# A change to a kernel

A Trainium2 kernel in raw Bass. Each change is traced through the code before it is run; then its result is given, and at the end why.

## The inputs

From the reference program:

~~~python
D_MODEL = 2048
BATCH = 1
SEQ = 256
DEPTH = 1
HEAD_DIM = 64
N_Q_HEADS = 16
N_KV_HEADS = 4
ATTN_WIDTH = N_Q_HEADS * HEAD_DIM
KV_WIDTH = N_KV_HEADS * HEAD_DIM
WINDOW = 128
BLOCK = 128
RWKV_HEAD = 64
N_RWKV_HEADS = 16
RWKV_WIDTH = N_RWKV_HEADS * RWKV_HEAD
DECAY_LORA = 64
AAA_LORA = 64
MV_LORA = 32
GATE_LORA = 160
RWKV_GN_EPS = 64e-5
ATTN_COLS = ATTN_WIDTH + 2 * KV_WIDTH
SHIFT_WIDTH = 3 * RWKV_WIDTH + DECAY_LORA + AAA_LORA + GATE_LORA
IN_WIDTH = ATTN_COLS + SHIFT_WIDTH + 2 * D_MODEL
N_GROUPS = 4
EXPERTS_PER_GROUP = 8
N_EXPERTS = N_GROUPS * EXPERTS_PER_GROUP
TOP_K = 2
EXPERT_HIDDEN = D_MODEL // 4
MOE_BLOCK = 128
NORM_EPS = 1e-5
kernel_name = "hybrid_swa_rwkv7_hmoe"
~~~

The reference program's inputs, by name, type and shape:

~~~text
x: float32 [1, 256, 2048]
attn_norm_w: float32 [1, 2048]
w_in: float32 [1, 2048, 8992]
shift_mix: float32 [1, 3360]
attn_sinks: float32 [1, 16]
rwkv_w0: float32 [1, 1024]
rwkv_w_up: float32 [1, 64, 1024]
rwkv_a0: float32 [1, 1024]
rwkv_a_up: float32 [1, 64, 1024]
rwkv_g_up: float32 [1, 160, 1024]
rwkv_k_k: float32 [1, 1024]
rwkv_k_a: float32 [1, 1024]
rwkv_r_k: float32 [1, 16, 64]
rwkv_ln_w: float32 [1, 1024]
rwkv_ln_b: float32 [1, 1024]
vres_down: float32 [0, 2048, 32]
vres_mix: float32 [0, 32]
vres_up: float32 [0, 32, 1024]
vres_v0: float32 [0, 1024]
w_branch_a: float32 [1, 1024, 2048]
w_branch_b: float32 [1, 1024, 2048]
w_out: float32 [1, 2048, 2048]
ffn_norm_w: float32 [1, 2048]
router_group_w: float32 [1, 2048, 4]
router_group_b: float32 [1, 4]
router_expert_w: float32 [1, 2048, 32]
router_expert_b: float32 [1, 32]
expert_w_gate: float32 [1, 32, 2048, 512]
expert_w_up: float32 [1, 32, 2048, 512]
expert_w_down: float32 [1, 32, 512, 2048]
final_norm_w: float32 [2048]
~~~

## The kernel

This version passes the check below. Parts that the changes do not touch are left out, as marked.

~~~python
import concourse.bass as bass
from concourse import mybir
from contextlib import ExitStack
F32 = mybir.dt.float32
F32R = mybir.dt.float32r
I32 = mybir.dt.int32
ALU = mybir.AluOpType
ACT = mybir.ActivationFunctionType
AX = mybir.AxisListType
P = 128
TOK = 256
TT = TOK // P
# ... lines 13 to 22 left out
NEXP, NGRP, EPG = 32, 4, 8
HID = 512
GE = 4
CAP = 32
GROUPS = NEXP // GE
# ... lines 28 to 48 left out
CONST_COLS = (("ident", 128), ("ones", 128), ("tri", 256), ("upper", 128), ("blk", 128), ("mU", 64), ("mUi", 64),
# ... lines 50 to 55 left out
NCONST = _at
def constants():
# ... lines 58 to 66 left out
    put("ident", p == c)
# ... lines 68 to 87 left out
class Steps:
    def __init__(self, sem):
        self.sem, self.n, self.base = sem, 0, 0
    def on(self, ins):
        ins.then_inc(self.sem, 1)
        self.n += 1
# ... lines 94 to 101 left out
def hybrid_layer(nc, a, out):
    with ExitStack() as ctx:
# ... lines 104 to 106 left out
        def S(name):
            if name not in sems:
                sems[name] = ctx.enter_context(nc.semaphore(name))
            return sems[name]
        ring = sb("ring", [P, RING, SLOT])
        cst = sb("cst", [P, NCONST])
# ... lines 113 to 121 left out
        rstd = sb("rstd", [P, 6])
# ... lines 123 to 130 left out
        ps = ctx.enter_context(nc.psum_tensor("ps", [P, 8, 512], F32))
# ... lines 132 to 147 left out
        def C(name, n=None, at=0):
            w = dict(CONST_COLS)[name]
            return cst[:, CC[name] + at:CC[name] + at + (n or w)]
# ... lines 151 to 154 left out
        def A(at, n):
            return arena[:, at:at + n]
# ... lines 157 to 161 left out
        hT = A(HT, 4096).rearrange("p (k t) -> p k t", k=KT)
        zT = A(ZB, 6144).rearrange("p (c t) -> p c t", c=24)
        lz = A(LZ0, 768).rearrange("p (c t) -> p c t", c=3)
        wua, g1w, g2w, w0row = (A(LW0 + 1024 * i, 1024) for i in range(4))
        attnT = A(AT0, 2048).rearrange("p (c t) -> p c t", c=8)
        yT = zT[:, 16:24, :]
        def U(i, n=1):
            return A(T0 + 1024 * i, 1024 * n)
        x_sb = U(4, 4).rearrange("p (a d) -> p a d", a=TT)
        x_raw = A(ZB, 4096).rearrange("p (a d) -> p a d", a=TT)
# ... lines 172 to 175 left out
        kTa = A(T0 + 6144, 512).rearrange("p (c t) -> p c t", c=2)
        vA = A(T0 + 6656, 512).rearrange("p (a c) -> p a c", a=TT)
        gates = [[A(8192 + 1024 * (2 * b + g), 1024).rearrange("p (a n) -> p a n", a=TT) for g in range(2)] for b in range(2)]
        hfn = A(8192, 4096).rearrange("p (a d) -> p a d", a=TT)
        fout = A(0, 4096).rearrange("p (a d) -> p a d", a=TT)
        hfT = A(8192, 4096).rearrange("p (k t) -> p k t", k=KT)
        rw = U(14)[:, 0:576].rearrange("p (k n) -> p k n", k=KT)
        junk3 = A(20480, 512)
        sspart = rs[:, 1100:1108]
        XS = A(25344, 2048).rearrange("p (k s) -> p k s", k=KT)
        YS = A(27392, 512)
        GC, UC = A(27904, 512), A(28416, 512)
        OH = A(28928, 256)
        OHW = A(29184, 256)
        CTB = A(29440, 256)
        SGT = A(29696, 128)
        HIDT = A(29824, 128)
        FW = A(30464, 2048)
        fSG, fHID, fHT = A(4096, 1024), A(5120, 1024), A(6144, 1024)
        fhT = A(0, 4096).rearrange("p (k t) -> p k t", k=KT)
# ... lines 196 to 255 left out
        def place(n):
            p = n % 4
            if p % 2 == (p > 1):
                return A(12288 if p else 0, EW)
            return ring[:, 2:4, :].rearrange("p s n -> p (s n)") if p == 1 else ring[:, 0:2, :].rearrange("p s n -> p (s n)")
        def second_up(i):
            return FW if i == 0 else place(4)[:, 2048 * (i - 1):2048 * i]
# ... lines 263 to 274 left out
        def _(sp):
            def load(n, dst, src, turn=0, per=0):
                if per or n >= RING:
                    sp.wait_ge(S("chunk_used"), turn * per + (n - RING + 1))
                sp.dma_start(dst, src).then_inc(S(f"slot_full{n % RING}"), 16)
            xv = a["x"][0].rearrange("(a p) d -> p a d", p=P)
            sp.dma_start(cst[:, 0:256], a["consts"][:, 0:256]).then_inc(S("ident_in"), 16)
# ... lines 282 to 286 left out
            with sp.Fori(1, 3) as i:
                for c in range(4):
                    b, h = divmod(c, 2)
                    load(NZ + c, slot(NZ + c), zc[:, 8 * h:8 * h + 8, bass.ds(i * RW + (Z0 + 512 * b), 512)], turn=i, per=4)
# ... lines 291 to 337 left out
            for r in range(1, 4):
                sp.wait_ge(S("g0_rows"), r)
# ... lines 340 to 348 left out
            for i in range(UPG):
                sp.wait_ge(S("unit_used"), (GROUPS - 1) * UPG + (i - 3))
                uload(i, NEXP - GE + i // 3, True)
            def store_out(turn):
                for n in range(2 * TT):
                    t, h = divmod(n, 2)
                    sp.wait_ge(S("fin"), 2 * TT * turn + n + 1)
                    sp.dma_start(out[0].rearrange("(a p) d -> p a d", p=P)[:, t, 1024 * h:1024 * h + 1024],
                                 fout[:, t, 1024 * h:1024 * h + 1024]).then_inc(S("stored"), 16)
# ... lines 358 to 361 left out
            with sp.If(over > 0):
                sp.wait_ge(S("unit_used"), UPG * GROUPS)
                with sp.Fori(0, NEXP) as e:
# ... lines 365 to 376 left out
        def _(pool):
            pool.memset(vrow[:, :], 0.0).then_inc(S("vrow_zero"), 1)
            pool.wait_ge(S("slot_full0"), 16)
            pool.dma_start(cst[:, 256:NCONST], a["consts"][:, 256:NCONST]).then_inc(S("const_in"), 16)
# ... lines 381 to 387 left out
            for hh in range(HALVES):
                pool.wait_ge(S("lt_done"), hh + 1)
                for lv in range(1, 6):
                    if lv > 1:
                        pool.wait_ge(S("v1_ps"), 10 * hh + 2 * (lv - 1))
                    pool.tensor_tensor(U(6).rearrange("p (g x) -> p g x", g=16),
                                       U(8).rearrange("p (g x) -> p g x", g=16),
                                       tile16(C("lvlT", 64, 64 * lv)), ALU.mult).then_inc(S("ltm_done"), 1)
# ... lines 396 to 398 left out
            for nb in range(4):
                if nb == 2:
                    pool.dma_start(x_sb[:, :, :], a["x"][0].rearrange("(a p) d -> p a d", p=P)).then_inc(S("x2_in"), 16)
                if nb >= 2:
                    pool.wait_ge(S("mtr_ps"), TT * (nb - 1))
                for g in range(2):
                    pool.dma_start(gates[nb % 2][g], gate_d[:, :, D * g + 512 * nb:D * g + 512 * nb + 512])\
                        .then_inc(S(f"gate_in{nb % 2}"), 16)
            pool.wait_ge(S("unit_used"), 5)
            pool.dma_start(FW, a["final_norm_w"].partition_broadcast(P)).then_inc(S("fw_in"), 16)
        @block.tensor
        def _(pe):
            mm = nc.tensor.matmul
            def full(n, turn=0, per=0):
                pe.wait_ge(S(f"slot_full{n % RING}"), turn * (16 * per // RING) + 16 * (n // RING + 1))
            def tp(o, i):
                return nc.tensor.transpose(o, i, C("ident")[0:i.shape[0], 0:i.shape[0]])
            def transposes(src, ev):
                for g in range(8):
                    t, kq = divmod(g, 4)
                    for q in range(4):
                        k = 4 * kq + q
                        last = tp(ps[:, g, 128 * q:128 * q + 128], src[:, t, 128 * k:128 * k + 128])
                    last.then_inc(S(ev), 1)
            pe.wait_ge(S("ident_in"), 16)
            pe.wait_ge(S("anorm_in"), 16)
            tp(ps[:, 7, 0:16], vrow[0:16, :]).then_inc(S("pro_ps"), 1)
            for g, (t, kq) in enumerate(BLOCKS):
                if kq == 0:
                    pe.wait_ge(S(f"x_in{t}"), 16)
                if g == 7:
                    pe.wait_ge(S("pro_dve"), 1)
                for q in range(4):
                    k = 4 * kq + q
                    last = tp(ps[:, g, 128 * q:128 * q + 128], x_raw[:, t, 128 * k:128 * k + 128])
                last.then_inc(S("xt_ps"), 1)
# ... lines 435 to 444 stand in the diff
                for n, k in enumerate(ks):
                    mm(out, hi[:, 128 * n:128 * n + 128], both(k), start=start and n == 0, stop=False)
                    last = mm(out[:, 0:TOK], lo[:, 128 * n:128 * n + 128], hf(0, k), start=False, stop=stop and n == 7)
                return last
            with pe.Fori(0, 3) as i:
                for x in range(16):
                    b, h, c = x // 8, x // 4 % 2, x % 4
                    if x % 8 == 0:
                        pe.wait_ge(S("zs_done"), i * 8 + (1 + 4 * b))
                    if x in (0, 4):
                        pe.wait_ge(S("h_lo_done"), 4 + x)
                    if x == 3:
                        pe.wait_ge(S("pro_dve"), 5)
                    pe.wait_ge(S("w_lo"), i * 16 + (x + 1))
                    unit(x % 4, ps[:, 4 * b + c, :], range(8 * h, 8 * h + 8), h == 0, h == 1)\
                        .then_inc(S("w_used"), 1)
            for x in range(UQ):
                c = x % 4
                b, h = divmod(x // 4, 2)
                if x in (0, 8):
                    pe.wait_ge(S("zs_done"), 5 + 16 + 4 * b + 4)
                if x == 16:
                    pe.wait_ge(S("qk_done"), 4)
                pe.wait_ge(S("w_lo"), UZ + x + 1)
                buf = q_buffer(x)[0]
                if b < 2 or c < 2:
                    last = unit(buf, ps[:, 4 * (b % 2) + c, :], range(8 * h, 8 * h + 8), h == 0, h == 1)
                else:
                    for k in range(4):
                        kk = 8 * h + 4 * (c - 2) + k
                        for t in range(TT):
                            for p, (w, y) in enumerate(PRODUCTS):
                                last = mm(ps[:, 2 + t, 0:KV_W], hf(y, kk, 128 * t, 128),
                                          pieces(buf)[w][:, KV_W * k:KV_W * k + KV_W],
                                          start=kk == 0 and p == 0, stop=kk == KT - 1 and p == 2)
                last.then_inc(S("w_used"), 1)
# ... lines 481 to 564 left out
            for hh in range(HALVES):
# ... lines 566 to 575 left out
                for j in range(HJ):
# ... lines 577 to 579 left out
                    else:
                        wl = mm(ps[:, t, :], C("ones")[0:1, :], w0row[0:1, hc:hc + 512], start=False, stop=True)
# ... lines 582 to 587 left out
                for j in range(HJ):
                    for t in range(TT):
                        for cp in range(2):
                            q = slice(64 * cp, 64 * cp + 64)
                            o = 256 * (j % 2) + 128 * t
                            last = mm(ps[:, 4 * (1 - cp) + j // 2, o:o + 128], U(4)[q, 512 * t + 128 * j:512 * t + 128 * j + 128],
                                      C("tri")[q].rearrange("p (w n) -> p w n", w=2)[:, :, 64 * cp:64 * cp + 64],
# ... lines 595 to 598 left out
                for b in range(2):
                    last = mm(ps[:, 2 + b, :], C("blk"), U(7)[:, 512 * b:512 * b + 512], start=True, stop=True)
# ... lines 601 to 610 left out
                for b in range(2):
                    last = mm(ps[:, 4 + b, :], C("blk"), U(12)[:, 512 * b:512 * b + 512], start=True, stop=True)
# ... lines 613 to 637 left out
                for cp, hp, ci, j in pairs:
                    r = slice(64 * hp, 64 * hp + 64)
                    last = mm(ps[across(cp, hp), 4 + hp, 256 * ci + 64 * j:256 * ci + 64 * j + 64],
                              tk(AR[r, j, 0, :], 2 * ci + cp), C("ident")[r, 64 * hp:64 * hp + 64], start=True, stop=True)
# ... lines 642 to 766 left out
            def late_unit(left, buf, bank, ks, start, stop):
                for t in range(TT):
                    for n, k in enumerate(ks):
                        for p, (w, x) in enumerate(PRODUCTS):
                            last = mm(ps[:, bank + t, :], left[x][:, k, 128 * t:128 * t + 128],
# ... lines 772 to 795 left out
            def hf_transposes(nb):
                for t in range(TT):
                    pe.wait_ge(S("x2_done"), 2 * nb + t + 1)
                    for q in range(4):
                        last = tp(ps[:, OUT_BANK[nb] + t, 128 * q:128 * q + 128],
                                  x_sb[:, t, 512 * nb + 128 * q:512 * nb + 128 * q + 128])
# ... lines 802 to 832 left out
            AM = rs[:, 0:64].rearrange("p (a e) -> p a e", a=TT)
            mm(ps[:, 2, 0:64], C("upper"), rs[:, 0:64], start=True, stop=False)
            mm(ps[:, 2, 32:64], C("ones"), AM[:, 0, :], start=False, stop=True).then_inc(S("pos_ps"), 1)
            mm(ps[:, 1, 0:32], C("ones"), AM[:, 0, :], start=True, stop=False)
            mm(ps[:, 1, 0:32], C("ones"), AM[:, 1, :], start=False, stop=True).then_inc(S("count_ps"), 1)
            def gather(q):
                for k in range(4):
                    for t in range(TT):
                        last = mm(ps[:, 4 + q, 128 * k:128 * k + 128],
                                  hfn[:, t, 512 * q + 128 * k:512 * q + 128 * k + 128], OH[:, 128 * t:128 * t + 128],
                                  start=t == 0, stop=t == 1)
                last.then_inc(S("gather_ps"), 1)
            def scatter(t, banks, onto=False, quarters=range(4), stop=True):
                for nb in quarters:
                    last = mm(ps[:, banks[nb], :], CTB[32 * nb:32 * nb + 32, 128 * t:128 * t + 128], YS[32 * nb:32 * nb + 32, :],
                              start=not onto, stop=stop, tile_position=(32 * nb, 0))
                last.then_inc(S("scatter_ps"), 1)
            def carried(t, nb, bank):
                mm(ps[:, bank, :], C("ident"), x_sb[:, t, 512 * nb:512 * nb + 512], start=True, stop=False)
            def up_rows(bank, j, w, i):
                for c in range(4):
                    k = 4 * i + c
                    last = mm(ps[32 * c:32 * c + 32, bank, :], XS[:, k, 32 * j:32 * j + 32], w[:, HID * c:HID * c + HID],
                              start=i == 0, stop=i == 3, tile_position=(0, 32 * c))
                return last
            def experts(g, first, last_group):
                pe.wait_ge(S("oh_done"), g + 1)
                if not first:
                    pe.wait_ge(S("adds_done"), g * 8 - 2)
                def landed(i):
                    more = (i % 4 < 3) + (3 if i % 4 == 0 and not (first and i == 0) else 0)
                    pe.wait_ge(S(f"place{i % 4}"), g * 48 + 16 * (i // 4 + 1 + more))
                def gate_rows(j, i):
                    if j == 0:
                        pe.wait_ge(S("xs_done"), g * 4 + (i + 1))
                    return up_rows(0, j, place(3 * j)[:, 2048 * i:2048 * i + 2048], i)
                for q in range(4):
# ... lines 870 to 879 stand in the diff
                    def first_scatter():
                        pe.wait_ge(S("ys_done"), g * 4 + j)
                        pe.wait_ge(S("xs_done"), g * 4 + 4)
                        if not (first and j == 1):
                            pe.wait_ge(S("adds_done"), g * 8 + (2 * j - 2))
                        if last_expert:
                            for nb in range(4):
                                carried(0, nb, 4 + nb)
                        scatter(0, (4, 5, 6, 7), last_expert, stop=not last_expert)
                    if new:
                        gate_rows(0, 3).then_inc(S("g0_rows"), 1)
                        pe.wait_ge(S("g0_rows"), 4)
                        pe.sem_inc(S("unit_used"), 1)
                    else:
                        landed(3 * j)
                        pe.wait_ge(S("gc_done"), g * 4 + j)
                        for i in range(4):
                            if last_expert and i == 2:
                                first_scatter()
                                pe.wait_ge(S("slot_full2"), SLOT_LOADS - 48)
                            last = gate_rows(j, i)
                        last.then_inc(S("unit_used"), 1)
                    if not (new or last_expert):
                        first_scatter()
                    def up_wave(i):
                        if last_expert and i != 1:
                            ev, count = (("slot_full0", SLOT_LOADS), None, ("slot_full1", SLOT_LOADS), ("up_last", 0))[i]
                            pe.wait_ge(S(ev), count + 16)
                        elif i == 0:
                            landed(3 * j + 1)
                        last = up_rows(1, j, second_up(i) if first and j == 1 else place(3 * j + 1)[:, 2048 * i:2048 * i + 2048], i)
                        if i == 3:
                            last.then_inc(S("unit_used"), 1)
                    def counts():
                        pe.wait_ge(S("ohw_done"), g * 4 + (j + 1))
                        for t in range(TT):
                            last = tp(ps[:, 3, 128 * t:128 * t + 128], OHW[:, 128 * t:128 * t + 128])
                        last.then_inc(S("ct_ps"), 1)
                        pe.wait_ge(S("ct_done"), g * 4 + (j + 1))
                    def folded(m):
                        pe.wait_ge(S(("gc_done", "uc_done")[m]), g * 4 + (j + 1))
                        for k in range(4):
                            last = mm(ps[:, 3, 128 * m + 32 * k:128 * m + 32 * k + 32], (GC, UC)[m][:, 128 * k:128 * k + 128],
                                      C("fold"), start=True, stop=True)
                        if m:
                            last.then_inc(S("fold_ps"), 1)
                    if new:
                        pe.wait_ge(S("flag_set"), 1)
                    else:
                        pe.wait_ge(S("uc_done"), g * 4 + j)
                    if last_expert:
                        pe.wait_ge(S("hid_done"), g * 4 + j)
                        scatter(1, (2, 3, 2, 3), False, (0, 1))
                    up_wave(0)
                    up_wave(1)
                    if last_expert:
                        pe.wait_ge(S("adds_done"), g * 8 + (2 * j - 1))
                        scatter(1, (2, 3, 2, 3), False, (2, 3))
                    up_wave(2)
                    if last_expert:
                        pe.wait_ge(S("adds_done"), g * 8 + 2 * j)
                        counts()
                        folded(0)
                    up_wave(3)
                    if not (new or last_expert):
                        pe.wait_ge(S("adds_done"), g * 8 + (2 * j - 1))
                        scatter(1, (4, 5, 6, 7))
                    if not last_expert:
                        if not new:
# ... lines 949 to 959 stand in the diff
                    landed(3 * j + 2)
                    for k in range(4):
                        if last_expert and k >= 2:
                            pe.wait_ge(S(("down_third", "down_last")[k - 2]), 16)
                        for nb in range(4):
                            last = mm(ps[32 * nb:32 * nb + 32, 2, :], HIDT[:, 32 * k:32 * k + 32],
                                      place(3 * j + 2)[:, 2048 * k + 512 * nb:2048 * k + 512 * nb + 512],
                                      start=k == 0, stop=k == 3, tile_position=(0, 32 * nb))
                    last.then_inc(S("unit_used"), 1)
            experts(0, True, False)
            with pe.Fori(1, GROUPS - 1) as g:
                experts(g, False, False)
# ... lines 972 to 982 stand in the diff
                        last = tp(ps[:, b, 128 * (k % 4):128 * (k % 4) + 128], hfn[:, t, 128 * k:128 * k + 128])
                last.then_inc(S("fb_tp"), 1)
                pe.sem_inc(S("fb_dn_ps"), 1)
                with pe.Fori(0, NEXP) as e:
                    pe.wait_ge(S("fb_up_in"), e * 64 + 64)
                    pe.wait_ge(S("fb_acc"), e * 2 + 1)
                    for w in range(2):
                        for t in range(TT):
                            for k in range(KT):
                                last = mm(ps[:, 2 * w + t, :], fhT[:, k, 128 * t:128 * t + 128],
                                          slot(2 * w + k // 8)[:, k % 8, :], start=k == 0, stop=k == KT - 1)
                    last.then_inc(S("fb_up_used"), 1)
                    pe.wait_ge(S("fb_hid"), e + 1)
                    for t in range(TT):
                        for k in range(4):
                            last = tp(ps[:, 4 + t, 128 * k:128 * k + 128], fHID[:, 512 * t + 128 * k:512 * t + 128 * k + 128])
                    last.then_inc(S("fb_ht_ps"), 1)
                    pe.wait_ge(S("fb_ht"), e + 1)
                    pe.wait_ge(S("fb_down_in"), e * 32 + 32)
                    for t in range(TT):
                        for nb in range(4):
                            for k in range(4):
                                last = mm(ps[:, 4 * t + nb, :], fHT[:, 512 * t + 128 * k:512 * t + 128 * k + 128],
                                          ring[:, k // 2, 2048 * (k % 2) + 512 * nb:2048 * (k % 2) + 512 * nb + 512],
                                          start=k == 0, stop=k == 3)
                        last.then_inc(S("fb_dn_ps"), 1)
                pe.nop()
        @block.scalar
        def _(act):
            f = nc.scalar.activation
            own = Steps(S("act_step"))
            act.wait_ge(S("vrow_zero"), 1)
            def rows(name, src, at=0, n=None):
                r = VEC[name] + at
                act.dma_start(vrow[r:r + n, 0:src.shape[-1]], src).then_inc(S("anorm_in" if name == "anorm" else "vec_in"), 16)
            rows("anorm", a["attn_norm_w"][0].rearrange("(k p) -> k p", p=P), n=16)
# ... lines 1019 to 1029 left out
            def squares(src, dst, ev):
                for t in range(TT):
                    f(dst[:, t, :], src[:, t, :], ACT.Square, accum_out=rstd[:, t:t + 1]).then_inc(S(ev), 1)
# ... lines 1033 to 1037 left out
            for t in range(TT):
                act.wait_ge(S(f"x_in{t}"), 16)
                f(junk[:, t, :], x_raw[:, t, :], ACT.Square, accum_out=rstd[:, t:t + 1]).then_inc(S("ss_done"), 1)
# ... lines 1041 to 1043 left out
            f(rstd[:, 2:4], rstd[:, 2:4], ACT.Sqrt).then_inc(S("rt_done"), 1)
# ... lines 1045 to 1089 left out
            def gate_out():
# ... lines 1091 to 1099 left out
                f(gtmp[:, t, :], ps[:, GD_BANK[b] + t if b < GD else 6 + t, :], ACT.Sigmoid, scale=rstd[:, 4 + t:5 + t])\
# ... lines 1101 to 1103 left out
            for x in range(UX + LAG):
# ... lines 1105 to 1116 left out
                elif e == UQ - 1:
                    act.wait_ge(S("w_used"), 4 + UZ + UQ)
                    for t in range(TT):
                        f(vA[:, t, :], ps[:, 2 + t, 0:KV_W], ACT.Copy, scale=rstd[:, 4 + t:5 + t]).then_inc(S("va_done"), 1)
# ... lines 1121 to 1156 left out
            for hh in range(HALVES):
# ... lines 1158 to 1165 left out
                f(U(7), U(6), ACT.Square).then_inc(S("sq_done"), 1)
# ... lines 1167 to 1209 left out
                f(U(4), U(5), ACT.Square).then_inc(S("ysq_done"), 1)
# ... lines 1211 to 1230 left out
            def x2_squares(nb, t):
# ... lines 1232 to 1234 left out
                f(junk3, x_sb[:, t, 512 * nb:512 * nb + 512], ACT.Square, accum_out=sspart[:, 4 * t + nb:4 * t + nb + 1])\
# ... lines 1236 to 1244 left out
                if x > 8 and x % 8 == 6:
                    hft_out(act, f, [ACT.Copy], x // 8 - 1, 0, "hft_act")
            x2_squares(3, 0)
            hft_out(act, f, [ACT.Copy], 3, 0, "hft_act")
            x2_squares(3, 1)
            act.wait_ge(S("ms_done"), 2)
            f(rstd[:, 2:4], rstd[:, 2:4], ACT.Sqrt).then_inc(S("rt_done"), 1)
            act.wait_ge(S("rstd_done"), 1)
            act.wait_ge(S("lg_ps"), 1)
            for q in range(4):
                for t in range(TT):
                    f(hfn[:, t, 512 * q:512 * q + 512].rearrange("q (k p) -> q k p", k=4),
                      x_sb[:, t, :].rearrange("q (p k) -> q k p", k=KT)[:, 4 * q:4 * q + 4, :],
                      ACT.Copy, scale=rstd[:, 4 + t:5 + t]).then_inc(S("hfn_done"), 1)
            act.wait_ge(S("rt_in"), 1)
            f(rs[:, 400:408], rs[:, 400:408], ACT.Exp).then_inc(S("rt_ex"), 1)
            act.wait_ge(S("rt_in"), 2)
            f(rs[:, 408:410], rs[:, 408:410], ACT.Exp).then_inc(S("rt_ex"), 1)
            act.wait_ge(S("flag_set"), 1)
            over = act.value_load(flag[0:1, 0:1], min_val=0, max_val=1)
            def experts(g, last_group=False):
                for j in range(GE):
                    act.wait_ge(S("unit_used"), g * UPG + (3 * j + 1))
                    f(by_row(GC), ps[:, 0, :].rearrange("s (m k) -> s m k", k=4), ACT.Copy).then_inc(S("gc_done"), 1)
                    act.wait_ge(S("ct_ps"), g * 4 + (j + 1))
                    f(CTB, ps[:, 3, 0:256], ACT.Copy).then_inc(S("ct_done"), 1)
                    act.wait_ge(S("fold_ps"), g * 4 + (j + 1))
                    f(SGT, ps[:, 3, 0:128], ACT.Sigmoid).then_inc(S("sg2_done"), 1)
                    if last_group and j == GE - 1:
                        f(rstd[:, 0:2], rstd[:, 0:2], ACT.Sqrt)
                    act.wait_ge(S("unit_used"), g * UPG + (3 * j + 3))
                    f(YS, ps[:, 2, :], ACT.Copy).then_inc(S("ys_done"), 1)
            experts(0)
            with act.Fori(1, GROUPS - 1) as g:
                experts(g)
            experts(GROUPS - 1, True)
            act.wait_ge(S("scatter_ps"), 2 * NEXP)
# ... lines 1282 to 1292 stand in the diff
                for n in range(8):
                    t, nb = divmod(n, 4)
                    if n:
                        act.wait_ge(S("tail_sq"), 3 + n)
                    f(junk3, x_sb[:, t, 512 * nb:512 * nb + 512], ACT.Square, accum_out=sspart[:, 4 * t + nb:4 * t + nb + 1])\
                        .then_inc(S("tail_sq"), 1)
                    if n in (4, 7):
                        t = n // 7
                        act.wait_ge(S("ms_done"), 3 + TT + t)
                        f(rstd[:, 2 + t:3 + t], rstd[:, 2 + t:3 + t], ACT.Sqrt).then_inc(S("rt_done"), 1)
            with act.If(over > 0):
                with act.Fori(0, NEXP) as e:
                    act.wait_ge(S("fb_up_used"), e + 1)
                    for t in range(TT):
                        last = f(fSG[:, 512 * t:512 * t + 512], ps[:, t, :], ACT.Sigmoid)
                    last.then_inc(S("fb_sg"), 1)
                    act.wait_ge(S("fb_ht_ps"), e + 1)
                    f(fHT.rearrange("p (b n) -> p b n", b=2), ps[:, 4:6, :], ACT.Copy).then_inc(S("fb_ht"), 1)
                act.wait_ge(S("fb_acc"), TT * NEXP + 1)
                finish()
        @block.vector
        def _(dve):
            v = nc.vector
            st = Steps(S("dve_step"))
            def step(ins):
                st.on(ins)
                st.last(dve)
            def inv_rms(r, squared="ss_done", count=2):
                dve.wait_ge(S(squared), count)
                if r == 1:
                    step(v.tensor_reduce(rstd[:, 0:2], sspart.rearrange("p (t n) -> p t n", t=TT), AX.X, ALU.add))
                v.tensor_scalar(rstd[:, 2:4], rstd[:, 0:2], 1.0 / D, NORM_EPS, ALU.mult, ALU.add).then_inc(S("ms_done"), 1)
                dve.wait_ge(S("rt_done"), r + 1)
                step(v.reciprocal(rstd[:, 4:6], rstd[:, 2:4]))
            def block(g):
                t, kq = BLOCKS[g]
                return slice(0, P), slice(4 * kq, 4 * kq + 4), slice(128 * t, 128 * t + 128)
# ... lines 1330 to 1349 left out
            v.tensor_scalar(rstd[:, 2:4], rstd[:, 0:2], 1.0 / D, NORM_EPS, ALU.mult, ALU.add).then_inc(S("ms_done"), 1)
# ... lines 1351 to 1353 left out
            step(v.reciprocal(rstd[:, 4:6], rstd[:, 2:4]))
            for t in range(TT):
                v.tensor_scalar(diag[:, t, :], C("ident"), rstd[:, 4 + t:5 + t], None, ALU.mult).then_inc(S("pro_dve"), 1)
# ... lines 1357 to 1457 left out
            for u in range(4):
# ... lines 1459 to 1462 left out
                for h in range(8):
                    head = 8 * hg + h
                    slope = 2.0 ** (-8.0 * (head + 1) / QH)
                    last = v.scalar_tensor_tensor(out=probs[:, h, 0:w], in0=C("dist", w, 256 - w), scalar=-slope,
# ... lines 1467 to 1490 left out
            for hh in range(HALVES):
# ... lines 1492 to 1527 left out
                v.tensor_tensor(g16(U(12)), ps[:, 0:2, :].rearrange("p b (g x) -> p (b g) x", g=8), tile16(C("m1L")),
                                ALU.mult).then_inc(S("x0_done"), 1)
                dve.wait_ge(S("x0_done"), hh + 1)
                v.scalar_tensor_tensor(out=g16(U(12)), in0=g16(U(12)), scalar=-1.0, in1=tile16(C("eye")),
# ... lines 1532 to 1534 left out
                v.tensor_tensor(g16(U(8)), lt[:, :, 0, :], tile16(C("mU")), ALU.mult)
                v.tensor_tensor(g16(U(9)), lt[:, :, 1, :], tile16(C("mUi")), ALU.mult).then_inc(S("lt_done"), 1)
                dve.wait_ge(S("lt_done"), hh + 1)
                step(v.tensor_tensor(g16(U(14)), g16(U(8)), tile16(C("lvlT", 64)), ALU.mult))
                dve.wait_ge(S("half_ps"), half_at("mt", hh))
                mt = ps[:, 0:4, :].rearrange("p b (g w x) -> p (b g) w x", g=4, w=2)
                v.tensor_tensor(g16(U(10)), mt[:, :, 0, :], tile16(C("mU")), ALU.mult)
                v.tensor_tensor(g16(U(11)), mt[:, :, 1, :], tile16(C("mUi")), ALU.mult).then_inc(S("mt_done"), 1)
                for hp, cp in ((0, None), (1, 0), (1, 1)):
                    q = slice(0, P) if cp is None else slice(64 * cp, 64 * cp + 64)
                    w = slice(0, P) if cp is None else slice(64 - 64 * cp, 128 - 64 * cp)
                    eye = C("eye")[q].unsqueeze(1).to_broadcast([q.stop - q.start, 8, 64])
# ... lines 1547 to 1568 left out
                v.tensor_tensor(g16(U(10)), ps[:, 2:4, :].rearrange("p b (g x) -> p (b g) x", g=8), tile16(C("eye")),
# ... lines 1570 to 1614 left out
                if hh == 1:
                    st.on(last)
                    v_lo(1)
                    st.last(dve)
# ... lines 1619 to 1645 left out
            def x2(nb):
                dve.wait_ge(S("v_used"), UM + 8 * nb + 8)
                for t in range(TT):
                    xs = x_sb[:, t, 512 * nb:512 * nb + 512]
# ... lines 1650 to 1680 left out
            slots = C("slot")
            dve.wait_ge(S("lg_ps"), 1)
            for t in range(TT):
                last = v.scalar_tensor_tensor(out=LG[:, t, :], in0=ps[:, 2 + t, 0:36], scalar=rstd[:, 4 + t:5 + t],
# ... lines 1685 to 1687 left out
            def beaten(out, pairs_, x, n, tie):
                shape = [P, TT, n, n]
                step(v.tensor_tensor(pairs_, x.unsqueeze(2).to_broadcast(shape), x.unsqueeze(3).to_broadcast(shape), ALU.subtract))
                step(v.tensor_tensor(pairs_, pairs_, C(tie).rearrange("p (m n) -> p m n", m=n).unsqueeze(1).to_broadcast(shape),
# ... lines 1692 to 1734 left out
            def added(t, banks, ev, quarters=range(4)):
                for nb in quarters:
                    xs = x_sb[:, t, 512 * nb:512 * nb + 512]
                    last = v.tensor_tensor(xs, xs, ps[:, banks[nb], :], ALU.add)
                last.then_inc(S(ev), 1)
# ... lines 1740 to 1759 left out
            def experts(g, first, last_group):
# ... lines 1761 to 1763 left out
                if first:
                    picked_weights()
                for j in range(GE):
                    last_expert = last_group and j == GE - 1
                    if not (first and j == 0 or last_expert):
                        dve.wait_ge(S("scatter_ps"), g * 8 + (2 * j - 1))
                        added(0, (4, 5, 6, 7), "adds_done")
                    if last_expert:
                        for h in range(2):
                            dve.wait_ge(S("scatter_ps"), g * 8 + (2 * j + h))
                            added(1, (2, 3, 2, 3), "adds_done", (2 * h, 2 * h + 1))
                    dve.wait_ge(S("unit_used"), g * UPG + (3 * j + 2))
                    v.tensor_copy(by_row(UC), ps[:, 1, :].rearrange("s (m k) -> s m k", k=4)).then_inc(S("uc_done"), 1)
                    if not (first and j == 0 or last_expert):
                        dve.wait_ge(S("scatter_ps"), g * 8 + 2 * j)
                        added(1, (4, 5, 6, 7), "adds_done")
                    if j == 1 and not last_group:
                        one_hots(lambda at: bass.ds(g * GE + (at + GE), GE))
                    dve.wait_ge(S("sg2_done"), g * 4 + (j + 1))
                    v.tensor_tensor(HIDT, SGT, ps[:, 3, 0:128], ALU.mult).then_inc(S("silu_done"), 1)
                    dve.wait_ge(S("silu_done"), g * 4 + (j + 1))
                    v.tensor_tensor(HIDT, HIDT, ps[:, 3, 128:256], ALU.mult).then_inc(S("hid_done"), 1)
                    if not (last_group and j == GE - 1):
                        weighted(lambda at: bass.ds(g * GE + (at + j + 1), 1))
            experts(0, True, False)
            with dve.Fori(1, GROUPS - 1) as g:
                experts(g, False, False)
            experts(GROUPS - 1, False, True)
            def last_ms(turn, t):
                dve.wait_ge(S("tail_sq"), 3 + 4 * t + 4 if turn else 1 + 2 * t)
                if turn:
                    step(v.tensor_reduce(rstd[:, t:t + 1], sspart[:, 4 * t:4 * t + 4], AX.X, ALU.add))
                elif t:
                    step(v.tensor_reduce(rstd[:, 1:2], sspart[:, 4:6], AX.X, ALU.add))
                v.tensor_scalar(rstd[:, 2 + t:3 + t], rstd[:, t:t + 1], 1.0 / D, NORM_EPS, ALU.mult, ALU.add).then_inc(S("ms_done"), 1)
            def last_rstd(turn, t):
                dve.wait_ge(S("rt_done"), 3 + TT * turn + t)
# ... lines 1801 to 1808 stand in the diff
                last_rstd(turn, 0)
                last_scale(turn, 0, 0)
                last_ms(turn, 1)
                last_scale(turn, 0, 1)
                last_rstd(turn, 1)
# ... lines 1814 to 1828 stand in the diff
                for b in range(8):
                    t, kq = divmod(b, 4)
                    last = v.tensor_tensor(fhT[:, 4 * kq:4 * kq + 4, 128 * t:128 * t + 128],
                                           ps[:, b, :].rearrange("p (k t) -> p k t", k=4),
                                           rep(vec("fnorm", 4 * kq, 4), 128), ALU.mult)
                last.then_inc(S("fb_acc"), 1)
                with dve.Fori(0, NEXP) as e:
                    dve.wait_ge(S("fb_sg"), e + 1)
                    for w, src, ev in ((0, fSG, "fb_silu"), (1, fHID, "fb_hid")):
                        if w:
                            dve.wait_ge(S("fb_silu"), e + 1)
                        for t in range(TT):
                            o = slice(512 * t, 512 * t + 512)
                            last = v.tensor_tensor(fHID[:, o], src[:, o], ps[:, 2 * w + t, :], ALU.mult)
                        last.then_inc(S(ev), 1)
                    for t in range(TT):
                        dve.wait_ge(S("fb_dn_ps"), e * 2 + (t + 2))
                        xs = x_sb[:, t, :].rearrange("p (b n) -> p b n", b=4)
                        v.scalar_tensor_tensor(out=xs, in0=ps[:, 4 * t:4 * t + 4, :],
                                               scalar=rs[:, bass.ds(e + (192 + 32 * t), 1)], in1=xs,
                                               op0=ALU.mult, op1=ALU.add).then_inc(S("fb_acc"), 1)
                        dve.wait_ge(S("fb_acc"), e * 2 + (t + 2))
                last_ms(1, 0)
                finish(1)
_INS = ["x", "attn_norm_w", "w_in", "shift_mix", "attn_sinks", "rwkv_w0", "rwkv_w_up", "rwkv_a0", "rwkv_a_up",
        "rwkv_g_up", "rwkv_k_k", "rwkv_k_a", "rwkv_r_k", "rwkv_ln_w", "rwkv_ln_b", "w_branch_a", "w_branch_b",
        "w_out", "ffn_norm_w", "router_group_w", "router_group_b", "router_expert_w", "router_expert_b",
        "expert_w_gate", "expert_w_up", "expert_w_down", "final_norm_w"]
def kernel(**inputs):
    import numpy as _np
    import concourse.bacc as _bacc
    from concourse import mybir as _mybir
    from concourse.bass_utils import run_bass_kernel_spmd as _run
    nc = _bacc.Bacc("TRN2", target_bir_lowering=False, num_devices=1)
    arrays, aps = {}, {}
    for name in _INS:
        arrays[f"in_{name}"] = _np.ascontiguousarray(inputs[name])
# ... lines 1866 to 1872 left out
~~~

## The check

Each version is built for the chip and then run in the instruction-level simulator with its race detector on. The run must end, and the outputs must be finite and agree with the reference within bounds. A version can fail by a data race, a semaphore race, a deadlock, NaN or inf, wrong values, a read of memory that it has not written, or a refusal by the build. The simulator fills memory that was never written with NaN and refuses most reads of bytes that still belong to an earlier tile. The race detector takes semaphore waits and drains, with what follows from them, as order. Queue order serves between TensorE's matmuls and transposes, except in the row-tile case below; on another engine it does not order a compute instruction's write after an earlier compute instruction's read, whatever the distance. It also counts as data races, when nothing orders them, two engines on one PSUM bank and 32-partition quadrant, reads included; two matmuls from different row tiles of one tiling mode into one bank and quadrant; and two Pool instructions in which different Q7 cores both read or both write the same 16 partitions, the cores being counted from each operand's start partition. A wait on an engine's compute instruction covers its earlier compute instructions. Most reads of SBUF or PSUM bytes last written under another tensor's name are refused, padding included.

## Change 1, to the kernel above

~~~diff
--- before.py
+++ after.py
@@ -435,10 +435,15 @@
             pe.wait_ge(S("ht_done"), 2)
             pe.wait_ge(S("vec_in"), 16 * 11)
             tp(ps[:, 0, 0:NVEC], vrow[0:NVEC, :]).then_inc(S("pro_ps"), 1)
+            def keep_clock(n, bank):
+                for _ in range(n):
+                    mm(ps[:, bank, 0:256], C("ident"), cst[:, 0:256], start=True, stop=True)
+            keep_clock(4, 1)
             pe.wait_ge(S("pro_dve"), 1 + TT)
             for t in range(TT):
                 last = mm(ps[:, 3, 128 * t:128 * t + 128], C("ones"), diag[:, t, :], start=True, stop=True)
             last.then_inc(S("pro_ps"), 1)
+            keep_clock(2, 1)
             pe.wait_ge(S("pro_dve"), 4)
             def unit(buf, out, ks, start, stop):
                 hi, lo = pieces(buf)
@@ -870,10 +875,10 @@
                     if first:
                         pe.wait_ge(S("hfn_done"), 2 * q + 2)
                     gather(q)
-                    if first and q < 3:
-                        if q == 0:
+                    if first and q:
+                        if q == 1:
                             landed(0)
-                        gate_rows(0, q).then_inc(S("g0_rows"), 1)
+                        gate_rows(0, q - 1).then_inc(S("g0_rows"), 1)
                 for j in range(GE):
                     new = first and j == 0
                     last_expert = last_group and j == GE - 1
@@ -949,11 +954,7 @@
                             pe.wait_ge(S("hid_done"), g * 4 + j)
                         counts()
                         folded(0)
-                    if last_expert:
-                        carried(1, 0, 0)
                     folded(1)
-                    if last_expert:
-                        carried(1, 1, 1)
                     pe.wait_ge(S("hid_done"), g * 4 + (j + 1))
                     if not new:
                         pe.wait_ge(S("ys_done"), g * 4 + j)
@@ -972,11 +973,10 @@
             experts(GROUPS - 1, False, True)
             pe.wait_ge(S("ys_done"), NEXP)
             scatter(0, (4, 5, 6, 7), True)
-            scatter(1, (0, 1, 2, 3), True, (0, 1))
-            scatter(1, (0, 1, 2, 3), False, (2, 3))
+            scatter(1, (0, 1, 2, 3))
             over = pe.value_load(flag[0:1, 0:1], min_val=0, max_val=1)
             with pe.If(over > 0):
-                pe.wait_ge(S("tail_add"), 2)
+                pe.wait_ge(S("tail_add"), 3)
                 for b in range(8):
                     t, kq = divmod(b, 4)
                     for k in range(4 * kq, 4 * kq + 4):
@@ -1282,11 +1282,10 @@
             f(A(4096, 2048), ps[:, 4:8, :].rearrange("p b n -> p (b n)"), ACT.Square, accum_out=rstd[:, 0:1]).then_inc(S("tail_sq"), 1)
             act.wait_ge(S("ms_done"), 3)
             f(rstd[:, 2:3], rstd[:, 2:3], ACT.Sqrt).then_inc(S("rt_done"), 1)
-            act.wait_ge(S("scatter_ps"), 2 * NEXP + 1)
-            f(A(6144, 1024), ps[:, 0:2, :].rearrange("p b n -> p (b n)"), ACT.Square, accum_out=sspart[:, 4:5])\
-                .then_inc(S("tail_sq"), 1)
-            act.wait_ge(S("tail_add"), 1)
-            f(A(7168, 1024), x_sb[:, 1, 1024:2048], ACT.Square, accum_out=sspart[:, 5:6]).then_inc(S("tail_sq"), 1)
+            for h in range(2):
+                act.wait_ge(S("tail_add"), h + 1)
+                f(A(6144 + 1024 * h, 1024), x_sb[:, 1, 1024 * h:1024 * h + 1024], ACT.Square, accum_out=sspart[:, 4 + h:5 + h])\
+                    .then_inc(S("tail_sq"), 1)
             act.wait_ge(S("ms_done"), 4)
             f(rstd[:, 3:4], rstd[:, 3:4], ACT.Sqrt).then_inc(S("rt_done"), 1)
             def finish():
@@ -1801,8 +1800,7 @@
                 step(v.reciprocal(rstd[:, 4 + t:5 + t], rstd[:, 2 + t:3 + t]))
             def last_scale(turn, t, h):
                 o = slice(1024 * h, 1024 * h + 1024)
-                b = 0 if t else 4 + 2 * h
-                y = x_sb[:, t, o] if turn or t and h else ps[:, b:b + 2, :].rearrange("p b n -> p (b n)")
+                y = x_sb[:, t, o] if turn or t else ps[:, 4 + 2 * h:6 + 2 * h, :].rearrange("p b n -> p (b n)")
                 v.scalar_tensor_tensor(out=fout[:, t, o], in0=y, scalar=rstd[:, 4 + t:5 + t], in1=FW[:, o],
                                        op0=ALU.mult, op1=ALU.mult).then_inc(S("fin"), 1)
             def finish(turn):
@@ -1814,15 +1812,14 @@
                 last_scale(turn, 1, 0)
                 last_scale(turn, 1, 1)
             dve.wait_ge(S("fw_in"), 16)
-            dve.wait_ge(S("scatter_ps"), 2 * NEXP + 2)
+            dve.wait_ge(S("scatter_ps"), 2 * NEXP + 1)
+            added(1, (0, 1, 2, 3), "tail_add", (0, 1))
+            last_ms(0, 0)
             added(1, (0, 1, 2, 3), "tail_add", (2, 3))
-            last_ms(0, 0)
             finish(0)
             with dve.If(over > 0):
                 for nb in range(4):
-                    v.tensor_copy(x_sb[:, 0, 512 * nb:512 * nb + 512], ps[:, 4 + nb, :])
-                for nb in range(2):
-                    last = v.tensor_copy(x_sb[:, 1, 512 * nb:512 * nb + 512], ps[:, nb, :])
+                    last = v.tensor_copy(x_sb[:, 0, 512 * nb:512 * nb + 512], ps[:, 4 + nb, :])
                 last.then_inc(S("tail_add"), 1)
                 dve.wait_ge(S("fb_tp"), 1)
                 dve.wait_ge(S("stored"), 32 * TT)
~~~

### Trace

1. Diff inventory.
- `keep_clock(4, 1)` and `keep_clock(2, 1)`: six new matmuls, `cst[:, 0:256]` through `ident` into bank 1 columns 0:256, no increments.
- First group: `gate_rows(0, q)` after `gather(q)` becomes `gate_rows(0, q - 1)` for q = 1..3. It touches bank 0, `g0_rows`, `place0`, `xs_done`.
- `carried(1, 0, 0)` and `carried(1, 1, 1)` removed: banks 0 and 1, reads of `x_sb[:, 1]`.
- The final two t=1 scatters become one `scatter(1, (0, 1, 2, 3))`, with start on all four banks. `scatter_ps` loses one increment.
- PE fallback waits `tail_add` 3 instead of 2.
- ACT squares both halves of `x_sb[:, 1]` after `tail_add` 1 and 2. It no longer reads banks 0 and 1.
- `last_scale` reads `x_sb` for t=1.
- The DVE tail has two `added` calls with `last_ms(0, 0)` between them. The fallback drops the copies of banks 0 and 1.

2. `keep_clock` operands. The stationary is `C("ident")` [128, 128], the moving is [128, 256] fp32, and the output is 256 fp32 columns, half a bank. Both operands lie in `cst[:, 0:256]`, ident then ones, loaded by the DMA that increments `ident_in`. PE already waited `ident_in` 16. The operands are legal and written. Each matmul has start and stop, and ident times finite constants is finite.

3. Does anyone still read bank 1 when the first four dummies write it? Bank 1 received block g=1 of the x transposes (`ps[:, g, ...]`). Its evacuation into `hT` is in DVE lines 1330 to 1349, left out. PE stands behind `pe.wait_ge(S("ht_done"), 2)`. With one increment per block in g order, 2 means blocks 0 and 1 are out. With one increment per token tile, 2 means everything is out. A wait of 2 ahead of a write to bank 0 alone fits either count. A third arrangement, in which block 0 alone raises it twice, cannot be excluded from the printed text. This stays as a residual risk, not a shown fault.

4. The two later dummies follow `pro_dve` 3, and bank 1 has no reader introduced between. The next real use is `unit(1, ps[:, 1, :], ...)` at x = 1, h = 0, with start=True, on TensorE. TensorE matmuls complete in program order, so the dummy values are overwritten. All dummies use K=128, so no row tiles separate them. They carry no increment, so `pro_ps` keeps its counts.

5. Gate rows in the first group, by hand.
- q=0: wait `hfn_done` 2, gather into bank 4, `gather_ps` 1.
- q=1: wait `hfn_done` 4, gather into bank 5, `landed(0)` waits `place0` >= 16*(0+1+1) = 32, then `gate_rows(0, 0)` waits `xs_done` 1 and raises `g0_rows` to 1.
- q=3: `gate_rows(0, 2)` waits `xs_done` 3, `g0_rows` 3.
- Then `gate_rows(0, 3)` gives 4, and `pe.wait_ge(S("g0_rows"), 4)` is met.

The start flag is at i == 0 and stop at i == 3, still in order 0, 1, 2, 3 on bank 0. `landed(0)` still precedes the first read of `place(0)`.

6. Can that delay close a cycle? SP waits `g0_rows` 1..3 and loads afterwards. The delayed PE work needs `hfn_done`, and ACT produces that from `x_sb`, `rstd` and `lg_ps`, none fed by `g0_rows` in the printed lines. `xs_done` follows `gather_ps`, which now comes earlier relative to the gate rows. No cycle forms.

7. `scatter_ps` arithmetic, GROUPS = 8. Group 0 gives 6 (j = 1..3), groups 1 to 6 give 8 each, so 54. In the last group j = 0..2 bring 60. The last expert has `first_scatter` (61) and two half scatters (62, 63). DVE waits g*8 + 2*j + h = 62 and 63, which matches. The final `scatter(0, ...)` makes 64 = 2*NEXP, and the single `scatter(1, ...)` makes 65. ACT waits 64 and DVE waits `2 * NEXP + 1` = 65. The old waits on 65 by ACT and 66 by DVE are gone with their increments.

8. Are banks 0..3 free for start=True? Bank 0: ACT's `GC` copy, and `folded(0)` waited `gc_done`. Bank 1: DVE's `UC` copy, and `folded(1)` waited `uc_done`. Bank 2: ACT's `YS` copy, closed by `pe.wait_ge(S("ys_done"), NEXP)`. Bank 3: the sigmoid and both `HIDT` products, closed by `hid_done` before the down matmuls. Each nb is another row tile (32*nb) but writes its own bank, so within this scatter no row tiles share one; the last expert's half scatters, which wrote banks 2 and 3 from other row tiles too, lie behind PE's `adds_done` waits.

9. Is the carried value kept? Formerly bank 0 and bank 1 held x plus the scatter. Now they hold only the scatter, and `added(1, (0, 1, 2, 3), "tail_add", (0, 1))` adds it to `x_sb[:, 1, 0:1024]`; the other half was already done that way. Token tile 0 still has `carried(0, ...)` under `scatter(0, ..., True)`. Each term counts once.

10. DVE reads `x_sb[:, 1]`, which its earlier `added(1, (2, 3, 2, 3), ...)` wrote, and the Vector pipeline alone does not make that safe: the Trainium skill's Vector page says the drain does not protect a same-engine read-after-write. `adds_done` ends at 6 + 48 + 6 + 2 = 62; PE waited g*8 + 2*j = 62 before `counts()`. PE's scatter then reached 65, which DVE awaited. That closes the dependency.

11. The tail, in order. ACT at 64: squares banks 4..7, `tail_sq` 1, waits `ms_done` 3. DVE at 65: adds from banks 0 and 1, `tail_add` 1; `last_ms(0, 0)` waits `tail_sq` 1, `ms_done` 3; adds from banks 2 and 3, `tail_add` 2. ACT: Sqrt, `rt_done` 3; h=0 after `tail_add` 1, `tail_sq` 2; h=1 after `tail_add` 2, `tail_sq` 3. DVE `last_ms(0, 1)` waits 1 + 2 = 3, then reduces `sspart[:, 4:6]`, both columns written. `ms_done` 4, `rt_done` 4. No mutual wait remains.

12. Conflicts there. While ACT reads banks 4..7, DVE reads 0 and 1, different banks. While ACT reads the first half of `x_sb[:, 1]`, DVE writes the second half. `last_scale(0, 0, h)` reads banks 4..7 after `tail_sq` 1. `last_scale(0, 1, h)` reads `x_sb[:, 1]` after `rt_done` 4, which ACT raises only after `tail_add` 2, so the DVE writes are visible. ACT's scratch, A(6144) and A(7168), is the old range, behind a later event. `fin` order is unchanged.

13. Fallback. `tail_add` becomes 3 after the four copies of banks 4..7 into `x_sb[:, 0]`; PE's 3 matches and covers all DVE reads of banks 0..7. ACT's read of banks 4..7 is covered through DVE's `tail_sq` 1 wait. `x_sb[:, 1]` already holds full sums, so the removed copies are not needed. `tail_sq` still ends turn 0 at 3, as `3 + n` expects.

14. Weighing. Counts, values and tail orders agree. The riskiest new access is the first dummy write to bank 1, closed as far as the printed lines go by `pe.wait_ge(S("ht_done"), 2)`; the evacuation behind it is unseen. If that count did not cover block 1, a bank race would come first. The forecast is a pass.

Verdict before the run: it passes the check (chance of passing: 83 in 100).

### Result

The version passed the check. It also gave the right result on a Trainium2 chip.

## Why change 1 passed

A near version failed with a data race:

~~~text
PsumBankConflict: PSUM bank conflict (core 0): Activation READ(ps) and the earlier DVE READ(ps) both use PSUM bank 4, partitions 0-31, and nothing orders them: the earlier instruction is DVE instruction #1031 and engine Activation is only synchronized with DVE instructions through #1030.
Prior Instruction I-9156 : DVE TensorTensor wait:S[scatter_ps]>=64 out=[dt.float32@arena_set:[[32512, 128], [1, 1024]]] in=[dt.float32@ps_set+2048:[[4096, 128], [1, 1024]], dt.float32@arena_set+30464:[[32512, 128], [1, 1024]]] op=AluOpType.mult  update:S[dve_step]++1
[cut]
~~~

From that version to this one (the hunks that bear on the fault; 3 others are left out):

~~~diff
--- before.py
+++ after.py
@@ -1283,9 +1283,8 @@
             act.wait_ge(S("ms_done"), 3)
             f(rstd[:, 2:3], rstd[:, 2:3], ACT.Sqrt).then_inc(S("rt_done"), 1)
-            act.wait_ge(S("scatter_ps"), 2 * NEXP + 1)
-            f(A(6144, 1024), ps[:, 0:2, :].rearrange("p b n -> p (b n)"), ACT.Square, accum_out=sspart[:, 4:5])\
-                .then_inc(S("tail_sq"), 1)
-            act.wait_ge(S("tail_add"), 1)
-            f(A(7168, 1024), x_sb[:, 1, 1024:2048], ACT.Square, accum_out=sspart[:, 5:6]).then_inc(S("tail_sq"), 1)
+            for h in range(2):
+                act.wait_ge(S("tail_add"), h + 1)
+                f(A(6144 + 1024 * h, 1024), x_sb[:, 1, 1024 * h:1024 * h + 1024], ACT.Square, accum_out=sspart[:, 4 + h:5 + h])\
+                    .then_inc(S("tail_sq"), 1)
             act.wait_ge(S("ms_done"), 4)
             f(rstd[:, 3:4], rstd[:, 3:4], ACT.Sqrt).then_inc(S("rt_done"), 1)
@@ -1802,15 +1801,10 @@
             def last_scale(turn, t, h):
                 o = slice(1024 * h, 1024 * h + 1024)
-                b = 0 if t else 4 + 2 * h
-                y = x_sb[:, t, o] if turn or t and h else ps[:, b:b + 2, :].rearrange("p b n -> p (b n)")
+                y = x_sb[:, t, o] if turn or t else ps[:, 4 + 2 * h:6 + 2 * h, :].rearrange("p b n -> p (b n)")
                 v.scalar_tensor_tensor(out=fout[:, t, o], in0=y, scalar=rstd[:, 4 + t:5 + t], in1=FW[:, o],
                                        op0=ALU.mult, op1=ALU.mult).then_inc(S("fin"), 1)
             def finish(turn):
                 last_rstd(turn, 0)
-                if turn:
-                    last_scale(turn, 0, 0)
-                else:
-                    y = fout[:, 0, 0:1024]
-                    v.tensor_scalar(y, y, rstd[:, 4:5], None, ALU.mult).then_inc(S("fin"), 1)
+                last_scale(turn, 0, 0)
                 last_ms(turn, 1)
                 last_scale(turn, 0, 1)
@@ -1819,15 +1813,12 @@
                 last_scale(turn, 1, 1)
             dve.wait_ge(S("fw_in"), 16)
-            dve.wait_ge(S("scatter_ps"), 2 * NEXP)
-            st.on(v.tensor_tensor(fout[:, 0, 0:1024], ps[:, 4:6, :].rearrange("p b n -> p (b n)"), FW[:, 0:1024], ALU.mult))
-            dve.wait_ge(S("scatter_ps"), 2 * NEXP + 2)
+            dve.wait_ge(S("scatter_ps"), 2 * NEXP + 1)
+            added(1, (0, 1, 2, 3), "tail_add", (0, 1))
+            last_ms(0, 0)
             added(1, (0, 1, 2, 3), "tail_add", (2, 3))
-            last_ms(0, 0)
             finish(0)
             with dve.If(over > 0):
                 for nb in range(4):
-                    v.tensor_copy(x_sb[:, 0, 512 * nb:512 * nb + 512], ps[:, 4 + nb, :])
-                for nb in range(2):
-                    last = v.tensor_copy(x_sb[:, 1, 512 * nb:512 * nb + 512], ps[:, nb, :])
+                    last = v.tensor_copy(x_sb[:, 0, 512 * nb:512 * nb + 512], ps[:, 4 + nb, :])
                 last.then_inc(S("tail_add"), 1)
                 dve.wait_ge(S("fb_tp"), 1)
~~~

In the tail, ACT and DVE both read banks 4 to 7. ACT squares `ps[:, 4:8, :]` once `scatter_ps` reaches 64, raising `tail_sq` to 1.

DVE's first read of bank 4 is now in `last_scale(0, 0, 0)`. Before it stand `last_ms(0, 0)`, whose `dve.wait_ge(S("tail_sq"), ...)` waits for 1 there, and `last_rstd(0, 0)`, which waits `rt_done` 3. The square is therefore over. While it runs, DVE's `added(1, (0, 1, 2, 3), "tail_add", (0, 1))` reads only banks 0 and 1.

The near version multiplied `ps[:, 4:6, :]` by `FW[:, 0:1024]` straight after `scatter_ps` 64, ahead of `last_ms(0, 0)`. The message prints that instruction, with `wait:S[scatter_ps]>=64` and `ps_set+2048`, which is bank 4. The Activation instruction is cut; it is likely the square, released by the same 64. The deciding rule is in the check and the Trainium skill's PSUM page: two engines on one bank and quadrant conflict, reads included. This version drops the early multiply, and `finish` calls `last_scale(turn, 0, 0)` again.

The kernel before the change had the same protection: `last_ms(0, 0)` came before `finish(0)`. The new reads of `x_sb[:, 1]` are held by `tail_add` 1 and 2.

The trace in hindsight. The forecast was right. Steps 11 and 12 decided it: DVE reads banks 4 to 7 only after `tail_sq` 1, and reads banks 0 and 1 while ACT squares. Recounted and agreeing: `scatter_ps` 60, 61, 62, 63, 64, 65; `adds_done` 62; `tail_sq` 3; `tail_add` 3 in the fallback; `place0` 32.



Step 3 rested on left-out lines for the evacuation of bank 1; the result settles that doubt for the simulator's detector, and the chip run gave the right result. Step 6 rested partly on left-out loads and `xs_done` lines; no deadlock occurred.

To carry over. When a kernel's tail is reordered so that one engine reads PSUM banks which another engine also reads, check that a semaphore raised by the first reader, or something else that orders its read, stands before the second read: two reads of one bank and quadrant that are released by the same producer count, with nothing else ordering them, still conflict.
